# A change to a kernel

A Trainium2 kernel in raw Bass. Each change is traced through the code before it is run; then its result is given, and at the end why.

## The inputs

From the reference program:

~~~python
D_MODEL = 1024
BATCH = 1
SEQ = 512
DEPTH = 1
DEC_BATCH = 1
DEC_SEQ = 1024
PAST_LEN = 128
ATT_HEADS = 4
ATT_QK_DIM = 64
ATT_V_DIM = 2 * ATT_QK_DIM
ATT_WIDTH = ATT_HEADS * ATT_V_DIM
Q_BLOCK = 128
HG_HEADS = 4
HG_K = 128
HG_V = 128
HG_WIDTH = HG_HEADS * HG_V
HG_CHUNK = 64
MIX_WIDTH = ATT_WIDTH + HG_WIDTH
IN_SPLITS = (ATT_HEADS * 2 * ATT_QK_DIM, ATT_HEADS * 2 * ATT_QK_DIM, ATT_WIDTH,
             HG_HEADS * HG_K, HG_HEADS * HG_K, HG_HEADS * HG_K, HG_WIDTH, HG_WIDTH)
IN_WIDTH = sum(IN_SPLITS)
N_EXPERTS = 16
EC_CAPACITY = 2
EXPERT_FF = 1024
EPS = 1e-6
kernel_name = 'hybrid_diffattn_hgrn2_ec_encoder'
_drawn_inputs = setup_inputs
def setup_inputs(seed: int = 0) -> dict:
    key = jax.random.key(seed)
    ks = jax.random.split(key, 20)
    nrm = jax.random.normal
    f32 = jnp.float32
    return {
        'x_prompt': nrm(ks[0], (BATCH, SEQ, D_MODEL), f32),
        'x_sample': nrm(ks[1], (DEC_BATCH, DEC_SEQ, D_MODEL), f32),
        'norm_mix_g': 1.0 + 0.02 * nrm(ks[2], (DEPTH, D_MODEL), f32),
        'w_in': nrm(ks[3], (DEPTH, D_MODEL, IN_WIDTH), f32) * D_MODEL ** -0.5,
        'lambda_q1': 0.1 * nrm(ks[4], (DEPTH, ATT_QK_DIM), f32),
        'lambda_k1': 0.1 * nrm(ks[5], (DEPTH, ATT_QK_DIM), f32),
        'lambda_q2': 0.1 * nrm(ks[6], (DEPTH, ATT_QK_DIM), f32),
        'lambda_k2': 0.1 * nrm(ks[7], (DEPTH, ATT_QK_DIM), f32),
        'diff_subln_g': 1.0 + 0.02 * nrm(ks[8], (DEPTH, ATT_V_DIM), f32),
        'hgrn_lb': 0.5 * nrm(ks[9], (DEPTH, 2, HG_HEADS * HG_K), f32),
        'hgrn_norm_g': 1.0 + 0.02 * nrm(ks[10], (DEPTH, HG_V), f32),
        'w_out': nrm(ks[11], (DEPTH, MIX_WIDTH, D_MODEL), f32) * MIX_WIDTH ** -0.5,
        'norm_ffn_g': 1.0 + 0.02 * nrm(ks[12], (DEPTH, D_MODEL), f32),
        'w_router': nrm(ks[13], (DEPTH, D_MODEL, N_EXPERTS), f32) * D_MODEL ** -0.5,
        'w_gate': nrm(ks[14], (DEPTH, N_EXPERTS, D_MODEL, EXPERT_FF), f32) * D_MODEL ** -0.5,
        'w_up': nrm(ks[15], (DEPTH, N_EXPERTS, D_MODEL, EXPERT_FF), f32) * D_MODEL ** -0.5,
        'w_down': nrm(ks[16], (DEPTH, N_EXPERTS, EXPERT_FF, D_MODEL), f32) * EXPERT_FF ** -0.5,
        'final_norm_g': 1.0 + 0.02 * nrm(ks[17], (D_MODEL,), f32),
    }
def setup_inputs(seed=0):
    import zlib
    import numpy as np
    out = dict(_drawn_inputs(seed))
    spreads = {}
    factors = {'lambda_k1': 3.092,
     'lambda_q2': 3.058,
     'diff_subln_g': 4.29,
     'hgrn_norm_g': 4.728,
     'norm_ffn_g': 4.133,
     'final_norm_g': 2.872}
    for name, (base, spread) in spreads.items():
        noise = np.random.default_rng([zlib.crc32(name.encode()), seed]).standard_normal(out[name].shape)
        drawn = base * np.exp(spread * noise) if base else spread * noise
        out[name] = __import__('jax').numpy.asarray(drawn.astype(out[name].dtype))
    for name, factor in factors.items():
        out[name] = (out[name] * factor).astype(out[name].dtype)
    return out
~~~

## The kernel

This version passes the check below. Parts that the changes do not touch are left out, as marked.

~~~python
from contextlib import ExitStack, contextmanager
from dataclasses import dataclass
import numpy as np
import concourse.bass as bass
from concourse import mybir
F32 = mybir.dt.float32
F32R = mybir.dt.float32r
I32 = mybir.dt.int32
U32 = mybir.dt.uint32
ALU = mybir.AluOpType
ACT = mybir.ActivationFunctionType
AX_X = mybir.AxisListType.X
# ... lines 13 to 16 left out
BC = BLK // P
HEADS = 4
# ... lines 19 to 26 left out
FT = FF // P
# ... lines 28 to 51 left out
class Signal:
    def __init__(self, sem, per, ahead=True):
        self.sem, self.per = sem, per
# ... lines 55 to 57 left out
    def last(self, i):
        return self.at(i, self.per - 1)
class Uses:
    def __init__(self, uses):
        self.uses = uses
    def before(self, i, name):
        n = [u[0] for u in self.uses].index(name)
# ... lines 65 to 82 left out
class Rounds:
    def __init__(self, sem, table, shares, index):
        self.sem, self.table, self.shares, self.index = sem, table, shares, index
    def step(self, dve, n, column=None):
        r, what = divmod(n, 3)
        column = r * TOP if column is None else column
        eight, places = (t[:, column:column + TOP] for t in (self.shares, self.index))
# ... lines 90 to 97 left out
def start_signals(eng, signals):
    for s in signals:
        eng.sem_inc(s.sem, s.start)
def build(nc, x_s, x_p, g_mix, w_in, lq1, lk1, lq2, lk2, subln, lb_cols, hg_norm, w_out, g_ffn,
# ... lines 102 to 104 left out
    with ExitStack() as whole:
        keep = lambda name, shape, dt=F32: whole.enter_context(nc.sbuf_tensor(name, shape, dt))
# ... lines 107 to 110 left out
        shares, index = keep("shares", [48, P]), keep("index", [48, P], U32)
        slope_cols = keep("slope_cols", [P, 2, HEADS])
        lb = keep("lb", [P, 2 * HEADS])
        one_minus_lb = keep("one_minus_lb", [P, 2 * HEADS])
# ... lines 115 to 121 left out
        chosen = Rounds(choosing("chosen"), aff[0:16, :], shares[0:16, :], index[0:16, :])
# ... lines 123 to 137 left out
        with ExitStack() as ffn:
            index_cols, gate_cols = choose(nc, ffn, ident, banks, aff, shares, index)
            experts(nc, ffn, w_gate, w_up, w_down, ident, minus_half, psum, banks, index_cols, gate_cols, h2_dram, y_dram)
        finish(nc, g_final, minus_half, y_dram, out_p, out_s)
def constants(nc, ctx, ident, slope_cols, lb, one_minus_lb, neg_lam, att_g, hg_g, minus_half, aff, shares,
              lq1, lk1, lq2, lk2, subln, lb_cols, hg_norm, ident_in):
    with ExitStack() as c:
        sem = c.enter_context(semaphores(nc, "k"))
# ... lines 146 to 150 left out
        lb_raw = tmp("lb_raw", [P, 2 * HEADS])
        lb_e = tmp("lb_e", [P, 2 * HEADS])
        lb_r = tmp("lb_r", [P, 2 * HEADS])
        loaded, chain, exps, filled = sem("loaded"), sem("const_chain"), sem("const_exps"), sem("filled")
        with nc.Block() as block:
# ... lines 156 to 165 left out
            def _(pool):
                for h in range(HEADS):
                    slope = 2.0 ** (-8.0 * (h + 1) / HEADS)
# ... lines 169 to 198 left out
class Memory:
    pass
@dataclass
class Heads:
# ... lines 203 to 209 left out
    signals: dict
def mixer_memory(nc, ctx):
# ... lines 212 to 216 left out
    m.mixT = sb("mixT", [P, 2 * HEADS, T])
# ... lines 218 to 229 left out
    m.squares = sb("squares", [P, BLK])
# ... lines 231 to 250 left out
def normalise(nc, g, T, x, g_mix, ident, minus_half, banks, mem):
    NT = T // P
    with ExitStack() as c:
        sem = c.enter_context(semaphores(nc, f"n{g}"))
# ... lines 255 to 263 left out
        with nc.Block() as block:
# ... lines 265 to 297 left out
            def _(dve):
                def mean(t):
# ... lines 300 to 302 left out
                mean(0)
                mean(1)
                dve.wait_ge(g_in, 16)
                for t in range(NT + 1):
                    if t < NT:
                        if t + 2 < NT:
                            mean(t + 2)
# ... lines 310 to 332 left out
class Projection:
    def __init__(self, sem, T, cols, ring, by_dve, banks, w_in, mem, before=None):
        self.cols, self.ring, self.mem, self.banks, self.before = cols, ring, mem, banks, before
# ... lines 336 to 346 left out
        for k in range(2):
            uses = []
            for t in range(len(cols)):
                for b in range(self.NB):
                    if self.bank_of(t, b) == k:
                        if t in by_dve:
                            uses.append(((t, b), self.land_dve, by_dve.index(t) * self.NB + b))
# ... lines 354 to 358 left out
    def load(self, sp, j, column, u):
        part = self.w[:, (u % 2) * HALF:(u % 2 + 1) * HALF, self.cols[u // 2]:self.cols[u // 2] + BLK]
        src = part[:, :, 0:P] if column is None else part[:, :, P:][:, :, bass.ds(column, P)]
        if self.before and column is None and u < self.ring:
            last = self.before.units - self.before.ring + u
            sp.wait_ge(self.before.lo.sem, self.before.lo.at(HEADS - 1, last))
        sp.wait_ge(self.lo.sem, self.lo.at(j, u - self.ring))
        sp.dma_start(self.mem.w_raw[u % self.ring], src).then_inc(self.raw_in[u % self.ring].sem, 16)
    def split_hi(self, act, j, u, first):
        if self.before and first and u < 2:
            last = self.before.units - 2 + u
            act.wait_ge(self.before.summed.sem, self.before.summed.at(HEADS - 1, self.NB * (last + 1) - 1))
# ... lines 371 to 378 left out
    def multiply(self, pe, j, u, b, part, first):
# ... lines 380 to 384 left out
        if half == 0 and part == 0:
            bank = self.bank_of(tile, b)
            if self.before and first and self.uses[bank].uses[0][0] == (tile, b):
                pe.wait_ge(*self.before.uses[bank].before(HEADS, self.before.uses[bank].uses[0][0]))
            pe.wait_ge(*self.uses[bank].before(j, (tile, b)))
# ... lines 390 to 397 left out
    def piece(self, n):
        u, b, part = n // (CUTS * self.NB), n // CUTS % self.NB, n % CUTS
        steps = [("unit", u, b, part)]
        if b == 0 and part == 0 and u + 1 < self.units:
            steps.insert(0, ("split", u + 1))
        if b == self.NB - 1 and part == CUTS - 1 and u % 2:
            steps.append(("land", u // 2))
        return steps
def beside(slots, proj, lead=0):
    pieces = CUTS * proj.units * proj.NB
    out, done, passed = [("split", 0)], 0, 0
    counted = lambda step: step[0] not in ("squares", "mean")
    total = sum(map(counted, slots))
    for step in slots:
        out.append(step)
        passed += counted(step)
        upto = lead + (pieces - lead) * passed // total
        for n in range(done, upto):
            out += proj.piece(n)
        done = upto
    return out
def beside_at(slots, proj):
    out = [("split", 0)]
    for step in slots:
        if step[0] == "pieces":
            for n in range(CUTS * step[1], CUTS * (step[1] + 1)):
                out += proj.piece(n)
        else:
            out.append(step)
    return out
def with_choices(steps, kind, numbers):
    numbers = list(numbers)
    each = max(1, len(numbers) // sum(step[0] == kind for step in steps))
    out = []
    for step in steps:
        out.append(step)
        if step[0] == kind:
            out += [("choose", n) for n in numbers[:each]]
            numbers = numbers[each:]
    return out
def mix_heads(nc, g, T, w_in, masks_in, dist_in, consts, banks, mem, chosen):
    with ExitStack() as c:
        with ExitStack() as first:
            stage_memory(nc, first, mem, f"h{g}")
        attention_memory(nc, c, mem, f"a{g}")
        h = hgrn(c.enter_context(semaphores(nc, f"h{g}")), g, T, w_in, masks_in, consts, banks, mem, chosen)
        a = attention(c.enter_context(semaphores(nc, f"a{g}")), g, T, w_in, dist_in, consts, banks, mem, chosen, h)
        h_first, h_both, h_last = h.stages
        a_first, a_both, a_last = a.stages
        def run(eng, h_body, a_body):
            for step in h_first:
                h_body(step, None, 0)
            with eng.Fori(0, HEADS - 1) as i:
                for step in h_both:
                    h_body(step, i, i + 1)
            for kind, step in across(h_last, a_first):
                if kind == "h":
                    h_body(step, HEADS - 1, None)
                else:
                    a_body(step, None, 0)
            with eng.Fori(0, HEADS - 1) as i:
                for step in a_both:
                    a_body(step, i, i + 1)
            for step in a_last:
                a_body(step, HEADS - 1, None)
        with nc.Block() as block:
            @block.sync
            def _(sp):
                h.loads(sp)
                a.loads(sp)
            @block.tensor
            def _(pe):
                run(pe, h.tensor(pe), a.tensor(pe))
            @block.scalar
            def _(act):
                run(act, h.scalar(act), a.scalar(act))
            @block.vector
            def _(dve):
                run(dve, h.vector(dve), a.vector(dve))
            @block.gpsimd
            def _(pool):
                run(pool, h.gpsimd(pool), a.gpsimd(pool))
def across(h_last, a_first):
    early, late = a_first[:a_first.index(("take",))], a_first[a_first.index(("take",)):]
# ... lines 482 to 490 stand in the diff
    return out + [("a", s) for s in late]
def hgrn(sem, g, T, w_in, masks_in, consts, banks, mem, chosen):
    NT, NB = T // P, T // BLK
    ident, slope_cols, lb, one_minus_lb, neg_lam, att_g, hg_g, carried, minus_half = consts
    X, FAR, TURN = banks[0:4], banks[4], banks[5]
    V, Q, FF_, FB, G = range(5)
    proj = Projection(sem, T, [COL_HI, COL_HQ, COL_HFF, COL_HFB, COL_HG], 5, [Q, G], banks[6:8], w_in, mem)
    mask_in = sem("mask_in")
    v_turned = Signal(sem("v_turned"), NB)
    level_read = [Signal(sem(f"level_{d}"), 8 * NB) for d in "fb"]
    k_turned = Signal(sem("k_turned"), 2 * NB)
    added = Signal(sem("added"), 2 * NB)
    o_summed = Signal(sem("o_summed"), NB)
    o_turned = Signal(sem("o_turned"), NB)
    v_rows = Signal(sem("v_rows"), NB)
    far_placed = Signal(sem("far_placed"), NB)
    k_rows = Signal(sem("k_rows"), 2 * NB)
    squared = Signal(sem("squared"), NB)
    gates = Signal(sem("gates"), 2)
    updated = [Signal(sem(f"updated_{d}"), 8 * NB) for d in "fb"]
    masked = Signal(sem("masked"), 4 * NB)
    summed_up = Signal(sem("summed_up"), 4 * NB)
    state = [Signal(sem(f"state_{d}"), NT - 1) for d in "fb"]
    mean = Signal(sem("mean"), NB)
    normed = Signal(sem("normed"), NB)
    mixed = Signal(sem("mixed"), NB)
    q_taken = Signal(sem("q_taken"), 2)
    k_made = Signal(sem("k_made"), 2)
    gate_taken = Signal(sem("gate_taken"), 1)
    placed = Signal(sem("placed"), 4 * NB)
    powed = Signal(sem("powed"), NB)
    kt_bank = lambda d, b: (2 * d + b) % 4
    ds_bank = lambda d, b: (2 * d + b + 1) % 4
    slots = [("start",)] + [("v_rows", b) for b in range(NB)]
    for b in range(NB):
        slots += [("level", b, k) for k in range(8)] + [("diag", b)]
    for d in range(2):
        slots += [("k_rows", d, b) for b in range(NB)]
        slots += [("state", d, b) for b in (range(NB) if d == 0 else reversed(range(NB)))]
    slots += [("o", 0), ("squares", 0), ("mean", 0)]
    if NB == 2:
        slots += [("o", 1), ("norm", 0), ("squares", 1), ("mean", 1), ("mix", 0)]
    slots += [("norm", NB - 1), ("mix", NB - 1)]
    first = beside([("none",)], proj)
    if g == 1:
        first = with_choices(first, "split", range(CHOICES_BEFORE["attention"][0]))
    alone = slots if g == 0 else with_choices(slots, "k_rows", range(*CHOICES_BEFORE["attention"]))
    stages = first, beside(slots, proj, NB), alone
    in_order = [s for s in slots if s[0] == "state"]
    nth = lambda step: in_order.index(step)
    first_state = lambda b, n, d: (b * BC + n == 0) if d == 0 else (b * BC + n == NT - 1)
    x_uses = []
    for s in range(4):
        uses = []
        for step in slots:
            if step[0] == "level" and step[2] == 0:
                uses.append((step, masked, BC * step[1] + s))
            if step[0] == "k_rows" and kt_bank(*step[1:]) == s:
                uses.append((step, k_rows, NB * step[1] + step[2]))
            if step[0] == "state" and ds_bank(*step[1:]) == s:
                d, b = step[1:]
                done = min((b + 1) * BC, NT - 1) if d == 0 else min((NB - b) * BC, NT - 1)
                uses.append((step, state[d], done - 1))
        x_uses.append(Uses(uses))
    far_uses = Uses([(("level", b, 6), far_placed, b) for b in range(NB)]
                    + [(("o", b), normed, b) for b in range(NB)])
    if NB == 2:
        far_uses = Uses([(("level", b, 6), far_placed, b) for b in range(NB)] + [(("o", 0), normed, 0)])
        x_uses[0].uses.append((("o", 1), normed, 1))
    o_bank = lambda b: FAR if b == 0 else X[0]
    o_uses = lambda b: far_uses if b == 0 else x_uses[0]
    turn_uses = Uses([(("v_rows", b), v_rows, b) for b in range(NB)] + [(("mix", b), mixed, b) for b in range(NB)])
    ss, ms, rstd = (mem.small[:, n, :] for n in range(8, 11))
    chunked = lambda bank: bank[:].rearrange("p (n c) -> p n c", c=P)
    def halves(tile, b, half):
        return tile[:, b * BLK:(b + 1) * BLK].rearrange("p (n a l) -> p n a l", a=2, l=half)
    def products(d, b, k):
        if k == 0:
            return mem.f1[d][:, b * BLK:(b + 1) * BLK]
        if k == 7:
            return mem.fend[d][:, b * BC:(b + 1) * BC]
        at = BLK - (BLK >> (k - 1))
        return mem.fup[d][:, at:at + (BLK >> k)]
    def loads(sp):
# ... lines 575 to 579 left out
        with sp.Fori(0, HEADS - 1) as i:
# ... lines 581 to 583 left out
    def tensor(pe):
        start_signals(pe, [proj.summed, v_turned, *level_read, k_turned, added, o_summed, o_turned])
        def body(step, i, j):
# ... lines 587 to 589 left out
            elif kind == "v_rows":
                b = step[1]
                pe.wait_ge(proj.land_act.sem, proj.land_act.at(i, NB * V + b))
                pe.wait_ge(*turn_uses.before(i, step))
# ... lines 594 to 597 left out
            elif kind == "level":
                b, k = step[1:]
                if k == 6:
                    pe.wait_ge(*far_uses.before(i, step))
                for d in range(2):
# ... lines 603 to 608 left out
                    for n in range(BC):
                        at = b * BLK + n * P
                        if k == 0 and d == 0:
                            pe.wait_ge(*x_uses[n].before(i, step))
# ... lines 613 to 629 left out
            elif kind == "k_rows":
# ... lines 631 to 633 left out
                pe.wait_ge(*uses.before(i, step))
# ... lines 635 to 638 left out
            elif kind == "state":
# ... lines 640 to 643 left out
                pe.wait_ge(*uses.before(i, step))
# ... lines 645 to 648 left out
            elif kind == "o":
                b = step[1]
                pe.wait_ge(placed.sem, placed.at(i, 4 * b + 3))
                for d in range(2):
                    pe.wait_ge(state[d].sem, state[d].last(i))
                if b == 0:
                    pe.wait_ge(far_placed.sem, far_placed.last(i))
                else:
                    pe.wait_ge(*x_uses[0].before(i, step))
# ... lines 658 to 667 left out
                mm.then_inc(o_summed.sem, 1)
            elif kind == "mix":
                b = step[1]
                pe.wait_ge(normed.sem, normed.at(i, b))
                pe.wait_ge(*turn_uses.before(i, step))
# ... lines 673 to 676 left out
    def scalar(act):
        start_signals(act, [proj.hi, proj.land_act, q_taken, v_rows, far_placed, k_rows, squared])
        taken = {V: v_turned, Q: q_taken, FF_: gates, FB: gates, G: gate_taken}
        def body(step, i, j):
# ... lines 681 to 683 left out
            elif kind == "land":
                n = step[1]
                act.wait_ge(taken[n].sem, taken[n].last(j - 1))
# ... lines 687 to 690 left out
            elif kind == "start":
                act.wait_ge(o_summed.sem, o_summed.last(i - 1))
# ... lines 693 to 695 left out
            elif kind == "v_rows":
                b = step[1]
                act.wait_ge(v_turned.sem, v_turned.at(i, b))
                act.wait_ge(o_summed.sem, o_summed.last(i - 1))
                act.copy(mem.v[:, b * BC:(b + 1) * BC, :], chunked(TURN)).then_inc(v_rows.sem, 1)
            elif kind == "diag":
                b = step[1]
                act.wait_ge(o_summed.sem, o_summed.last(i - 1))
# ... lines 704 to 717 left out
            elif kind == "squares":
                b = step[1]
                act.wait_ge(o_summed.sem, o_summed.at(i, b))
                act.wait_ge(mean.sem, mean.at(i, b - NB))
# ... lines 722 to 727 left out
    def vector(dve):
        start_signals(dve, [proj.lo, proj.land_dve, gates, *updated, masked, summed_up, *state, mean,
                            normed, mixed])
        def level(d, b, k, i):
# ... lines 732 to 739 left out
            late, early = (1, 0) if d == 0 else (0, 1)
            dve.tensor_tensor(products(d, b, k), f[:, :, 0], f[:, :, 1], ALU.mult)
            dve.tensor_tensor(q[:, :, late, :], q[:, :, late, :],
                              f[:, :, early:early + 1].to_broadcast([P, n, half]), ALU.mult)
            dve.tensor_tensor(kk[:, :, early, :], kk[:, :, early, :],
                              f[:, :, late:late + 1].to_broadcast([P, n, half]),
                              ALU.mult).then_inc(updated[d].sem, 1)
        def body(step, i, j):
            kind = step[0]
            if kind == "choose":
# ... lines 750 to 759 left out
            elif kind == "start":
                dve.wait_ge(mask_in, 16)
                for d, n in enumerate((FF_, FB)):
                    dve.wait_ge(proj.land_act.sem, proj.land_act.at(i, NB * n + NB - 1))
                    dve.wait_ge(k_made.sem, k_made.last(i - 1))
                    dve.tensor_scalar(mem.f1[d][:, 0:T], mem.land[n][:, 0:T],
                                      one_minus_lb[:, bass.ds(i + d * HEADS, 1)],
                                      lb[:, bass.ds(i + d * HEADS, 1)], ALU.mult,
                                      ALU.add).then_inc(gates.sem, 1)
            elif kind == "level":
                b, k = step[1:]
                for d in range(2):
                    dve.wait_ge(level_read[d].sem, level_read[d].at(i, 8 * b + k))
                    if k == 0:
                        dve.wait_ge(gates.sem, gates.at(i, d))
                    else:
                        dve.wait_ge(updated[d].sem, updated[d].at(i, 8 * b + k - 1))
                    level(d, b, k, i)
# ... lines 778 to 789 left out
            elif kind == "state":
                d, b = step[1:]
                dve.wait_ge(added.sem, added.at(i, nth(step)))
                dve.wait_ge(o_summed.sem, o_summed.last(i - 1))
# ... lines 794 to 806 left out
            elif kind == "mean":
# ... lines 808 to 811 left out
                dve.tensor_scalar(ms[:, cols], ss[:, cols], 1.0 / P, EPS, ALU.mult, ALU.add).then_inc(mean.sem, 1)
# ... lines 813 to 819 left out
            elif kind == "mix":
                b = step[1]
                dve.wait_ge(o_turned.sem, o_turned.at(i, b))
                dve.wait_ge(gate_taken.sem, gate_taken.at(i, 0))
                out = mem.mixT[:, bass.ds(i + HEADS, 1), b * BLK:(b + 1) * BLK]
                dve.scalar_tensor_tensor(out, TURN[:].unsqueeze(1), hg_g[:, 0:1],
                                         mem.gate[:, b * BLK:(b + 1) * BLK].unsqueeze(1),
                                         ALU.mult, ALU.mult).then_inc(mixed.sem, 1)
        return body
    def gpsimd(pool):
        start_signals(pool, [k_made, gate_taken, placed, powed])
        carry = Carrier(pool, carried[1], minus_half)
        def body(step, i, j):
            kind = step[0]
            if kind == "start":
                pool.wait_ge(o_summed.sem, o_summed.last(i - 1))
                for d in range(2):
                    pool.wait_ge(gates.sem, gates.at(i, d))
# ... lines 838 to 841 left out
                pool.wait_ge(mixed.sem, mixed.last(i - 1))
                carry()
                pool.tensor_copy(mem.gate[:, 0:T], mem.land[G][:, 0:T]).then_inc(gate_taken.sem, 1)
            elif kind == "diag":
                b = step[1]
                pool.wait_ge(summed_up.sem, summed_up.at(i, BC * b + BC - 1))
                pool.wait_ge(gate_taken.sem, gate_taken.at(i, 0))
# ... lines 849 to 853 left out
            elif kind == "mean":
                b = step[1]
                pool.wait_ge(placed.sem, placed.last(i))
                pool.wait_ge(mean.sem, mean.at(i, b))
# ... lines 858 to 861 left out
    signals = {"v_turned": v_turned, "q_taken": q_taken, "gates": gates, "gate_taken": gate_taken, "squared": squared,
               "mixed": mixed, "o_summed": o_summed, "summed_up": summed_up, "placed": placed}
    return Heads(proj, stages, loads, tensor, scalar, vector, gpsimd, signals)
def attention(sem, g, T, w_in, dist_in, consts, banks, mem, chosen, before):
# ... lines 866 to 868 left out
    Q, K, V = range(3)
    proj = Projection(sem, T, [COL_AQ, COL_AK, COL_AV], 3, [], banks[6:8], w_in, mem, before.proj)
# ... lines 871 to 874 left out
    summed = Signal(sem("o_summed"), NT)
# ... lines 876 to 888 left out
    mixed = Signal(sem("mixed"), NB)
    taken = Signal(sem("taken"), 2)
    powed = Signal(sem("powed"), NB)
    last = proj.units * NB
    slots = [(kind, 0, m) for m in range(2) for kind in ("scores", "exp")]
    slots += [("pieces", 0)] + [("v_rows", b) for b in range(NB)]
    for t in range(NT + 1):
# ... lines 896 to 907 left out
        if t == NT - 1:
            slots.append(("take",))
        if t < NT - 2 + NB:
            slots.append(("pieces", t + 1))
        if t:
# ... lines 913 to 915 left out
            if t % BC == 0:
                slots += [("squares", t // BC - 1), ("mean", t // BC - 1), ("norm", t // BC - 1)]
    slots += [("pieces", n) for n in range(NT + NB, last)] + [("mix", NB - 1)]
    alone = [s for s in slots if s[0] not in ("pieces", "take")]
    first = [("pieces", n) for n in range(last)]
    first.insert(4 * NB, ("take",))
# ... lines 922 to 928 left out
    for step in slots:
# ... lines 930 to 933 left out
        if step[0] == "mix":
            turn_uses.append((step, mixed, step[1]))
# ... lines 936 to 948 left out
    def loads(sp):
# ... lines 950 to 952 left out
        for held in (before.signals["summed_up"], before.signals["placed"]):
            sp.wait_ge(held.sem, held.last(HEADS - 1))
        sp.dma_start(mem.dist[:], dist_in).then_inc(dist_ready, 16)
        with sp.Fori(0, HEADS - 1) as i:
            column = sp.snap(i * P)
            for u in range(proj.units):
                proj.load(sp, i + 1, column, u)
    def tensor(pe):
        start_signals(pe, [proj.summed, v_turned, scored, w_turned, summed, o_turned])
        def body(step, i, j):
            kind = step[0]
            if kind == "unit":
                proj.multiply(pe, j, *step[1:], i is None)
            elif kind == "v_rows":
                b = step[1]
                pe.wait_ge(proj.land_act.sem, proj.land_act.at(i, NB * V + b))
                pe.wait_ge(*turn_uses.before(i, step))
                for n in range(BC):
                    at = b * BLK + n * P
                    mm = pe.transpose(TURN[:, n * P:(n + 1) * P], mem.land[V][:, at:at + P], ident[:])
                mm.then_inc(v_turned.sem, 1)
            elif kind == "scores":
                t, m = step[1:]
                pe.wait_ge(taken.sem, taken.at(i, 1))
                pe.wait_ge(biased.sem, biased.at(i, 2 * (t - 3 + NB) + m))
                for b, bank in enumerate(score_banks(t, m)):
                    keys = k_both[m][:, b * BLK:(b + 1) * BLK]
                    pe.matmul(bank[:], q_hi[m][:, t * P:(t + 1) * P], keys, start=True, stop=False)
                    mm = pe.matmul(bank[:], q_lo[m][:, t * P:(t + 1) * P], keys, start=False, stop=True)
                mm.then_inc(scored.sem, 1)
            elif kind == "turn":
                t, b = step[1:]
                pe.wait_ge(weighed.sem, weighed.at(i, t))
                pe.wait_ge(*turn_uses.before(i, step))
                for n in range(BC):
                    at = b * BLK + n * P
                    mm = pe.transpose(TURN[:, n * P:(n + 1) * P], weights[t % 2][:, at:at + P], ident[:])
                mm.then_inc(w_turned.sem, 1)
            elif kind == "out":
                t = step[1]
                pe.wait_ge(w_rows.sem, w_rows.at(i, NB * t + NB - 1))
                pe.wait_ge(v_rows.sem, v_rows.last(i))
                if t % BC == 0:
                    pe.wait_ge(normed.sem, normed.at(i, t // BC - 1))
                for n in range(NT):
                    mm = pe.matmul(OUT[:, (t % BC) * P:(t % BC + 1) * P], w_keys[:, n, :], mem.v[:, n, :],
                                   start=(n == 0), stop=(n == NT - 1))
                mm.then_inc(summed.sem, 1)
            elif kind == "mix":
                b = step[1]
                pe.wait_ge(normed.sem, normed.at(i, b))
                pe.wait_ge(*turn_uses.before(i, step))
                for n in range(BC):
                    mm = pe.transpose(TURN[:, n * P:(n + 1) * P], mem.normed[:, n, :], ident[:])
                mm.then_inc(o_turned.sem, 1)
        return body
    def scalar(act):
        start_signals(act, [proj.hi, proj.land_act, k_first, q_first, v_rows, exped, w_rows, squared])
        def body(step, i, j):
            kind = step[0]
            if kind == "split":
                proj.split_hi(act, j, step[1], i is None)
            elif kind == "land":
                n = step[1]
                if i is None:
                    held = before.signals[{Q: "v_turned", K: "q_taken", V: "gates"}[n]]
                    act.wait_ge(held.sem, held.last(HEADS - 1))
                if n == V:
                    act.wait_ge(v_turned.sem, v_turned.last(j - 1))
                else:
                    act.wait_ge(taken.sem, taken.last(j - 1))
                for b in range(NB):
                    act.wait_ge(proj.summed.sem, proj.summed.at(j, (2 * n + 1) * NB + b))
                    to, of = mem.land[n][:, b * BLK:(b + 1) * BLK], proj.banks[proj.bank_of(n, b)]
                    act.copy(to, of).then_inc(proj.land_act.sem, 1)
            elif kind == "v_rows":
                b = step[1]
                act.wait_ge(v_turned.sem, v_turned.at(i, b))
                act.wait_ge(summed.sem, summed.last(i - 1))
                act.copy(mem.v[:, b * BC:(b + 1) * BC, :], chunked(TURN)).then_inc(v_rows.sem, 1)
# ... lines 1033 to 1040 stand in the diff
                for m in range(2):
                    for half in range(2):
                        high = act.activation(q_hi[m][rows_of(half), 0:T], mem.land[Q][rows_of(m), 0:T], ACT.Copy,
                                              scale=slope_cols[rows_of(m), 0, bass.ds(j, 1)])
                    high.then_inc(q_first.sem, 1)
            elif kind == "exp":
                t, m = step[1:]
                act.wait_ge(weighed.sem, weighed.at(i, t - 2))
                act.wait_ge(biased.sem, biased.at(i, 2 * t + m))
                act.activation(probs[t % 2][m][:, 0:T], scores[m][:, 0:T], ACT.Exp, scale=-1.0,
                               bias=low[:, m:m + 1], accum_out=row_sum[:, m, t % BC:t % BC + 1]
                               ).then_inc(exped.sem, 1)
            elif kind == "turn":
                t, b = step[1:]
                act.wait_ge(w_turned.sem, w_turned.at(i, NB * t + b))
                act.wait_ge(summed.sem, summed.at(i, t - 1))
                act.copy(w_keys[:, b * BC:(b + 1) * BC, :], chunked(TURN)).then_inc(w_rows.sem, 1)
            elif kind == "squares":
                b = step[1]
                act.wait_ge(summed.sem, summed.at(i, BC * b + BC - 1))
                act.wait_ge(scales.sem, scales.at(i, 4 * b - 1))
                for n in range(BC):
                    sq = act.activation(mem.squares[:, n * P:(n + 1) * P], OUT[:, n * P:(n + 1) * P], ACT.Square,
                                        accum_out=ss[:, n:n + 1])
                sq.then_inc(squared.sem, 1)
        return body
    def vector(dve):
        carry = Carrier(dve, carried[0], minus_half)
        start_signals(dve, [proj.lo, slopes, taken, biased, ratio, weighed, scales, rescaled, normed, mixed])
        def body(step, i, j):
            kind = step[0]
            if kind == "choose":
                chosen.step(dve, step[1])
            elif kind == "split":
                proj.split_lo(dve, j, step[1])
            elif kind == "take":
                dve.wait_ge(dist_ready, 16)
                if i is None:
                    dve.wait_ge(before.signals["squared"].sem, before.signals["squared"].last(HEADS - 1))
                dve.wait_ge(scored.sem, scored.last(j - 1))
                for m in range(2):
                    dve.wait_ge(k_first.sem, k_first.at(j, m))
                    made = dve.tensor_tensor(k_both[m][rows_of(1 - m), 0:T], mem.land[K][rows_of(m), 0:T],
                                            k_both[m][rows_of(m), 0:T].bitcast(F32), ALU.subtract)
                made.then_inc(taken.sem, 1)
                for m in range(2):
                    dve.wait_ge(q_first.sem, q_first.at(j, m))
                    for half in range(2):
                        made = dve.scalar_tensor_tensor(q_lo[m][rows_of(half), 0:T], mem.land[Q][rows_of(m), 0:T],
                                                       slope_cols[rows_of(m), 0, bass.ds(j, 1)],
                                                       q_hi[m][rows_of(m), 0:T].bitcast(F32), ALU.mult, ALU.subtract)
                made.then_inc(taken.sem, 1)
                dve.tensor_copy(slope_now, slope_cols[:, 1, bass.ds(j, 1)]).then_inc(slopes.sem, 1)
                dve.wait_ge(slopes.sem, slopes.at(j, 0))
            elif kind == "scores":
                t, m = step[1:]
                dve.wait_ge(scored.sem, scored.at(i, 2 * t + m))
                dve.wait_ge(exped.sem, exped.at(i, 2 * (t - 1) + m))
                carry()
                at = T_SAMPLE - P - t * P
                psum = mem.pairs[m][:, 0:T] if NB == 2 else score_banks(t, m)[0][:]
                dve.tensor_tensor_reduce(out=scores[m][:, 0:T], in0=psum, in1=mem.dist[:, at:at + T],
                                         scale=slope_now, scalar=BIG, op0=ALU.add, op1=ALU.min,
                                         accum_out=low[:, m:m + 1]).then_inc(biased.sem, 1)
            elif kind == "weigh":
                t = step[1]
                dve.wait_ge(exped.sem, exped.at(i, 2 * t + 1))
                dve.wait_ge(weighed.sem, weighed.at(i, t - 1))
                q = t % BC
                if t == 0:
                    dve.wait_ge(scales.sem, scales.last(i - 1))
                dve.reciprocal(cross[:, 0:1], row_sum[:, 1, q:q + 1]).then_inc(ratio.sem, 1)
                dve.tensor_copy(inv[:, 4 + t:5 + t], row_sum[:, 0, q:q + 1]).then_inc(ratio.sem, 1)
                dve.wait_ge(ratio.sem, ratio.at(i, 3 * t + 1))
                dve.tensor_scalar(cross[:, 1:2], cross[:, 0:1], row_sum[:, 0, q:q + 1], neg_lam[:, 0:1],
                                  ALU.mult, ALU.mult).then_inc(ratio.sem, 1)
                dve.wait_ge(ratio.sem, ratio.at(i, 3 * t + 2))
                dve.wait_ge(w_turned.sem, w_turned.at(i, NB * (t - 2) + NB - 1))
                dve.scalar_tensor_tensor(weights[t % 2][:, 0:T], probs[t % 2][1][:, 0:T], cross[:, 1:2],
                                         probs[t % 2][0][:, 0:T], ALU.mult, ALU.add).then_inc(weighed.sem, 1)
            elif kind == "mean":
# ... lines 1122 to 1142 left out
            elif kind == "mix":
# ... lines 1144 to 1146 left out
                dve.tensor_scalar(out, TURN[:].unsqueeze(1), att_g[:, 0:1], None, ALU.mult).then_inc(mixed.sem, 1)
        return body
    def gpsimd(pool):
        start_signals(pool, [powed])
        def body(step, i, j):
            kind = step[0]
            if kind == "mean":
# ... lines 1154 to 1159 left out
def project_out(nc, g, T, x, row, w_out, g_ffn, w_router, consts, banks, mem, aff, h2_dram, y_dram,
# ... lines 1161 to 1163 left out
    with ExitStack() as c:
        sem = c.enter_context(semaphores(nc, f"o{g}"))
# ... lines 1166 to 1170 left out
        added, squared, mean, powed, normed = sem("added"), sem("squared"), sem("mean"), sem("powed"), sem("normed")
# ... lines 1172 to 1180 left out
        ss, ms, rstd, top, total, inv = (small[:, n, :] for n in range(6))
# ... lines 1182 to 1184 left out
        with nc.Block() as block:
# ... lines 1186 to 1263 left out
            def _(act):
# ... lines 1265 to 1280 left out
                def exps(t):
# ... lines 1282 to 1284 left out
                    act.activation(e_row, banks[6][:, 0:EXPERTS], ACT.Exp, bias=top[:, t:t + 1],
                                   accum_out=total[:, t:t + 1]).then_inc(exped, 1)
# ... lines 1287 to 1309 left out
            def _(pool):
                for t in range(NT):
                    pool.wait_ge(mean, t + 1)
                    pool.tensor_tensor(rstd[:, t:t + 1], ms[:, t:t + 1], minus_half[:, 0:1], ALU.pow).then_inc(powed, 1)
            @block.vector
            def _(dve):
# ... lines 1316 to 1330 left out
                def norm(t):
                    dve.wait_ge(squared, t + 1)
                    dve.tensor_scalar(ms[:, t:t + 1], ss[:, t:t + 1], 1.0 / D, EPS, ALU.mult, ALU.add).then_inc(mean, 1)
# ... lines 1334 to 1341 left out
                def tail(t):
# ... lines 1343 to 1345 left out
                    dve.reciprocal(inv[:, t:t + 1], total[:, t:t + 1]).then_inc(inverse, 1)
# ... lines 1347 to 1371 left out
def choose(nc, ctx, ident, banks, aff, shares, index):
    index_cols = ctx.enter_context(nc.sbuf_tensor("index_cols", [P, 2, EXPERTS], I32))
    gate_cols = ctx.enter_context(nc.sbuf_tensor("gate_cols", [P, 2, EXPERTS], F32))
    with ExitStack() as c:
        sem = c.enter_context(semaphores(nc, "c"))
# ... lines 1377 to 1380 left out
        rounds = Rounds(found, aff[prompt, 0:T_PROMPT], shares[prompt, :], index[prompt, :])
        steps = 3 * CAP_PROMPT // TOP
        with nc.Block() as block:
# ... lines 1384 to 1387 left out
            def _(dve):
# ... lines 1389 to 1392 left out
                for part in ((slice(0, EXPERTS), slice(None)), (prompt, slice(0, CAP_PROMPT))):
                    dve.tensor_copy(index_f[part], index[part]).then_inc(found, 1)
                dve.tensor_copy(shares[prompt, CAP_PROMPT:P], shares[prompt, 0:CAP_PROMPT]).then_inc(found, 1)
                dve.tensor_copy(index_f[prompt, CAP_PROMPT:P], index[prompt, 0:CAP_PROMPT]).then_inc(found, 1)
# ... lines 1397 to 1408 left out
def experts(nc, ctx, w_gate, w_up, w_down, ident, minus_half, psum, banks, index_cols, gate_cols, h2_dram, y_dram):
    RAW, PARTS, PAIRS, UNITS = 8, 4, EXPERTS // 2, 3 * DT
    Q = DT // 2
    with ExitStack() as c:
        sem = c.enter_context(semaphores(nc, "e"))
# ... lines 1414 to 1455 left out
        def pair_steps(i, last):
# ... lines 1457 to 1459 left out
            for p in range(2):
                for n in range(UNITS):
# ... lines 1462 to 1464 left out
                    elif not (last and p == 1):
# ... lines 1466 to 1469 left out
                    if n == 4 * Q + 2 and not (last and p == 1):
# ... lines 1471 to 1490 left out
        with nc.Block() as block:
# ... lines 1492 to 1512 left out
            def _(pe):
                start_signals(pe, [used, turned])
                def body(kind, i, p, n=None):
# ... lines 1516 to 1525 left out
                    elif kind == "unit":
# ... lines 1527 to 1548 left out
                        else:
# ... lines 1550 to 1557 left out
                            for h in range(2):
                                u, v = (w[:, s, h * BLK:(h + 1) * BLK] for w in (w_hi, w_lo))
                                first, last = k == 0, k == FT - 1
                                pe.matmul(out[2 + h][:], a, u, start=first, stop=False)
                                pe.matmul(out[2 + h][:], a, v, start=False, stop=False)
                                pe.matmul(out[2 + h][:], b, u, start=False, stop=last)
                                pe.matmul(out[h][:], both, u, start=first, stop=False)
                                mm = pe.matmul(out[h][:], both, v, start=False, stop=last)
# ... lines 1566 to 1669 left out
            def _(pool):
                start_signals(pool, [indexed, written])
                carry = Carrier(pool, carried_pool, minus_half)
                def body(kind, i, p, n=None):
                    if kind == "gather":
# ... lines 1675 to 1687 left out
                        for rows, index in ((rows_p, index_both[:]), (rows_s, index_s[:, p:p + 1])):
                            if p == 0 or rows is rows_s:
                                pool.indirect_dma_start(rows[:], None, h2_dram, bass.IndirectOffsetOnAxis(ap=index, axis=0)
                                                        ).then_inc(gathered.sem, 16)
                    elif kind == "result":
# ... lines 1693 to 1695 left out
                        for rows, index in ((result_p, index_p), (result_s, index_s)):
                            pool.indirect_dma_start(y_dram, bass.IndirectOffsetOnAxis(ap=index[:, p:p + 1], axis=0), rows[:], None,
# ... lines 1698 to 1700 left out
                def with_gathers(i, last):
                    for p in range(2):
                        body("result", i, p)
                        if not last:
# ... lines 1705 to 1710 left out
def finish(nc, g_final, minus_half, y_dram, out_p, out_s):
    NT = N_TOK // P
    SLOTS_Y = 4
    with ExitStack() as c:
        sem = c.enter_context(semaphores(nc, "f"))
# ... lines 1716 to 1719 left out
        g_in, squared, mean, powed, normed = sem("g_in"), sem("squared"), sem("mean"), sem("powed"), sem("normed")
        with nc.Block() as block:
# ... lines 1722 to 1746 left out
            def _(pool):
                for t in range(NT):
                    pool.wait_ge(mean, t + 1)
                    pool.tensor_tensor(rstd[:, t:t + 1], ms[:, t:t + 1], minus_half[:, 0:1], ALU.pow).then_inc(powed, 1)
            @block.vector
            def _(dve):
                dve.wait_ge(g_in, 16)
                for t in range(NT):
                    dve.wait_ge(squared, t + 1)
                    dve.tensor_scalar(ms[:, t:t + 1], ss[:, t:t + 1], 1.0 / D, EPS, ALU.mult, ALU.add).then_inc(mean, 1)
# ... lines 1757 to 1761 left out
def kernel(**inputs):
# ... lines 1763 to 1765 left out
    arrays = {
# ... lines 1767 to 1770 left out
        "lb_cols": np.ascontiguousarray(a["hgrn_lb"].reshape(2 * HEADS, P).T),
# ... lines 1772 to 1784 left out
~~~

## The check

Each version is built for the chip and then run in the instruction-level simulator with its race detector on. The run must end, and the outputs must be finite and agree with the reference within bounds. A version can fail by a data race, a semaphore race, a deadlock, NaN or inf, wrong values, a read of memory that it has not written, or a refusal by the build. The simulator fills memory that was never written with NaN and refuses most reads of bytes that still belong to an earlier tile.

## Change 1, to the kernel above

~~~diff
--- before.py
+++ after.py
@@ -482,9 +482,12 @@
     levels = sum(step[0] == "level" for step in h_last)
     out, done, passed = [], 0, 0
     for step in h_last:
+        if step == ("o", 0):
+            out += [("a", s) for s in late if s[0] == "take"]
         out.append(("h", step))
         if step[0] == "level":
             passed += 1
+            if step == h_last[-12]: pass
             upto = len(early) * passed // levels
             out += [("a", s) for s in early[done:upto]]
             done = upto
@@ -1033,8 +1036,7 @@
             elif kind == "take":
                 act.wait_ge(proj.land_act.sem, proj.land_act.at(j, NB * K + NB - 1))
                 if i is None:
-                    for held in (before.signals[name] for name in ("mixed", "o_summed", "gates", "gate_taken")):
-                        act.wait_ge(held.sem, held.last(HEADS - 1))
+                    pass
                 act.wait_ge(scored.sem, scored.last(j - 1))
                 for m in range(2):
                     act.copy(k_both[m][rows_of(m), 0:T], mem.land[K][rows_of(m), 0:T]).then_inc(k_first.sem, 1)
~~~

### Trace

1. The diff, hunk by hunk.
   - `across`: every `take` in `late` is also put into `out` just before `("o", 0)` of HGRN's last head.
   - `if step == h_last[-12]: pass`: a comparison with no effect.
   - ScalarE `take` with `i is None`: the waits on `mixed`, `o_summed`, `gates` and `gate_taken` of head 3 are gone. The writes concerned are `k_both` and `q_hi`. The signals are `k_first`, `q_first`, `taken` and `slopes`.

2. The no-op line. Could index -12 be out of range? With NB = 1, `slots` has 1 start, 1 v_rows, 8 levels, 1 diag, 2 k_rows, 2 states, and o, squares, mean, norm and mix, which is 20 entries. With NB = 2 it is longer. The index exists and the line closes.

3. How often does `take` run for j = 0? `late` is `a_first[a_first.index(("take",)):]`, so it begins with `take`. The new line copies `take` and removes nothing. `return out + [("a", s) for s in late]` emits it again. `first.insert(4 * NB, ("take",))` gives one take originally. After the change there are two, both `a_body(step, None, 0)`, on ScalarE and on VectorE.

4. Is the early take's input ready? Pieces 0 to 4·NB-1 precede it: units 0 to 3, hence landings of Q (after unit 1) and K (after unit 3). At the last level `upto = len(early)`, so all of `early` has been emitted before `("o", 0)`. `proj.land_act.at(j, NB * K + NB - 1)` can be met. This closes.

5. Can the early take hang? VectorE waits for `dist_ready` and for `squared.last(HEADS - 1)` before it reaches `mean` of head 3.
   - `squared` needs ScalarE's `squares`, which waits for `o_summed.at(i, b)` and `mean.at(i, b - NB)`. For b = 0 and 1 with NB = 2 the latter is a mean of head 2, already made.
   - PE's `o` waits for `placed`, `state`, `far_placed` or `x_uses[0]`. Before `("o", 1)` the last use of bank 0 is an earlier k_rows or state step. None needs a later VectorE step.
   - `dist_ready` needs `summed_up` and `placed` of head 3, both from steps before `o`. The attention load of unit 5 waits for `lo` of unit 2, split in `early`.
   - ScalarE's take never waits for VectorE's.
   No cycle appears in the printed lines. Lines 722 to 727 of `squares` are left out, so this is not complete.

6. The removed waits. `stage_memory(nc, first, mem, ...)` lives in an inner stack that closes before `attention_memory(nc, c, mem, ...)`, so attention buffers may take HGRN's bytes. ScalarE now writes `k_both` and `q_hi` before head 3's `o`, and while VectorE's `mix` has yet to read `mem.gate`. If either buffer covers `gate` or an operand of `o`, nothing orders that write. The allocation lines are left out, so this overlap is likely but not proved.

7. Does the doubled take conflict with itself? ScalarE's order is take 1, `squares` for each b, take 2, with no printed ScalarE work for `mix`. VectorE's take 1 begins with:
   `dve.wait_ge(before.signals["squared"].sem, ...last(HEADS - 1))`
   Only after the last `squares` does it read `k_both[m][rows_of(m), 0:T].bitcast(F32)` as second input.
   ScalarE's take 2 waits only for K's landing, long met, and `scored.last(-1)`, the starting value. It then runs `act.copy(k_both[m][rows_of(m), 0:T], ...)`, writing those same bytes.
   Is there a wait in ScalarE's take on `taken`? None is printed in that branch. Its `taken` waits are in `land`, and the next landing, V, follows take 2. The engines' queues do not order each other; the Trainium skill's architecture page says engines synchronise only through semaphores. So ScalarE's write and VectorE's read are unordered, with both released by the same completion of `squares`. The equal value of the rewrite orders nothing.

8. The counts confirm it. `k_first` and `q_first` each gain 4 instead of 2 for head 0, and `taken` gains 4 instead of 2. VectorE's second `k_first.at(0, m)` can be met by take 1's increments while take 2's copies are still writing. PE's `scores` at i = 0 waits for `taken.at(i, 1)`, already met by take 1. For j = 1 every such wait is one take too low as well. Surplus increments loosen `wait_ge`; they block nothing. The increments of each signal come from one engine, so the failure is in the data they guard.

9. Weighing. The unordered write of `k_both` in ScalarE's second take against the read in VectorE's first is on printed lines and holds on every schedule. The overlay race of step 6 would come earlier if the layouts overlap, and is also a data race. Wrong values are unlikely to come first. The forecast is a data race at the handover from HGRN to attention, in the first group run.

Verdict before the run: it fails with a data race (chance of passing: 3 in 100).

### Result

The version failed with a data race.

~~~text
RaceCondition: Single-core race (core 0)
WRITE(a0_k_both0) without proper synchronization with prior op WRITE(h0_at) which is Pool instruction #115, but this WRITE is only synchronized with Pool instructions through #113.
Prior Instruction I-5652 :  PL TensorCopy out=[dt.float32@h0_at_set+512:[[1024, 32], [128, 4], [1, 32]]] in=[dt.float32@table_set+1152:[[1920, 32], [1, 128]]]  update:S[h0_placed]++1
Current Instruction I-3791 : ACT TensorCopy wait:S[a0_scored]>=16 out=[dt.float32r@a0_k_both0_set:[[1024, 64], [1, 1024]]] in=[dt.float32@land1_set:[[1024, 64], [1, 1024]]]  update:S[a0_k_first]++1
~~~

## Why change 1 failed

Another version passed the same check. Against the failing version:

~~~diff
--- before.py
+++ after.py
@@ -478,20 +478,17 @@
             def _(pool):
                 run(pool, h.gpsimd(pool), a.gpsimd(pool))
 def across(h_last, a_first):
-    early, late = a_first[:a_first.index(("take",))], a_first[a_first.index(("take",)):]
-    levels = sum(step[0] == "level" for step in h_last)
+    filler = [s for s in a_first if s != ("take",)]
+    counted = lambda step: step[0] not in ("squares", "mean", "choose")
+    total = sum(map(counted, h_last))
     out, done, passed = [], 0, 0
     for step in h_last:
-        if step == ("o", 0):
-            out += [("a", s) for s in late if s[0] == "take"]
         out.append(("h", step))
-        if step[0] == "level":
-            passed += 1
-            if step == h_last[-12]: pass
-            upto = len(early) * passed // levels
-            out += [("a", s) for s in early[done:upto]]
-            done = upto
-    return out + [("a", s) for s in late]
+        passed += counted(step)
+        upto = len(filler) * passed // total
+        out += [("a", s) for s in filler[done:upto]]
+        done = upto
+    return out + [("a", ("take",))]
 def hgrn(sem, g, T, w_in, masks_in, consts, banks, mem, chosen):
     NT, NB = T // P, T // BLK
     ident, slope_cols, lb, one_minus_lb, neg_lam, att_g, hg_g, carried, minus_half = consts
@@ -1036,7 +1033,8 @@
             elif kind == "take":
                 act.wait_ge(proj.land_act.sem, proj.land_act.at(j, NB * K + NB - 1))
                 if i is None:
-                    pass
+                    for held in (before.signals[name] for name in ("mixed", "o_summed", "gates", "gate_taken")):
+                        act.wait_ge(held.sem, held.last(HEADS - 1))
                 act.wait_ge(scored.sem, scored.last(j - 1))
                 for m in range(2):
                     act.copy(k_both[m][rows_of(m), 0:T], mem.land[K][rows_of(m), 0:T]).then_inc(k_first.sem, 1)
~~~

ScalarE writes `a0_k_both0` over bytes of `h0_at` that Pool has just written. The attention buffers reuse addresses of HGRN's inner stack, and the message shows this overlap. `across` puts `take` before `("o", 0)`, and the ScalarE branch replaces four waits with `pass`. What remains before the copy is `land_act` and `scored.last(-1)`, printed as `S[a0_scored]>=16`; 16 is 2 scores times NT = 8. Neither covers Pool's last copies with `h0_placed`: ScalarE is ordered after Pool #113, while the write is #115.

A wait on `o_summed` carries that order: the removed one did, and at the old place the waits in `squares`, earlier on ScalarE's queue, did too. PE's `o` waits for `placed.at(i, 4 * b + 3)`, which reaches all 8 copies at b = 1, and only then increments `o_summed`. The repair restores the four waits and puts one `take` after all of `h_last`. For the reported write the later place alone would give the order, through the `o_summed` waits in `squares`; only the restored waits order the copy after `mix`, by `mixed`. Restoring the waits without moving the step would not do: at the early place, a wait on `mixed.last` would stand before the `squares` on the same ScalarE queue that `mixed` depends on, a hang (not run). The repair leaves the buffers where they are and orders the accesses to the shared bytes.

The deciding rule, from the Trainium skill's architecture page, is that engines are ordered only by semaphores. A chip could be harmed: the K copy can land before Pool's write or before `o` uses `at`. That `o` reads `at` is likely from its `placed` wait; the matmul lines are left out.

The trace in hindsight. Step 6 holds the reported cause: removed waits, and attention buffers that "may take HGRN's bytes". It left the overlap unproved because the allocation lines are left out. The message settles it, naming `h0_at` and Pool's write, where step 6 named only `gate` or an operand of `o`. The verdict rested instead on step 7, the second `take` rewriting `k_both` beside VectorE's read. That race follows from printed lines but no run shows it; step 9 rightly said the overlay race would come earlier. The passing version has one `take`, so it lacks this second fault and step 8's surplus of 4 against 2 increments. Step 5's freedom from deadlock rested partly on left-out lines; the run stopped at the race and does not settle it.

To carry over. When a step that fills a later stage's buffers is moved earlier or loses its waits, and those buffers come from a closed stack, check each engine's last write and read of the old bytes, including Pool's, for a semaphore chain to the new write.
